# A change to a kernel

A Trainium2 kernel in raw Bass. Each change is traced through the code before it is run; then its result is given, and at the end why.

## The inputs

From the reference program:

~~~python
D_MODEL = 2048
BATCH = 1
SEQ = 256
DEPTH = 1
HEAD_DIM = 64
MIX_WIDTH = D_MODEL
SWA_WIDTH = 3 * MIX_WIDTH // 8
SWA_HEADS = SWA_WIDTH // HEAD_DIM
SWA_KV_HEADS = SWA_HEADS // 3
SWA_GROUP = SWA_HEADS // SWA_KV_HEADS
WINDOW = 128
SWA_BLOCK = 128
REL_BUCKETS = 32
REL_MAX_DIST = 128
GLA_WIDTH = 3 * MIX_WIDTH // 8
GLA_HEADS = 4
GLA_DV = GLA_WIDTH // GLA_HEADS
GLA_DK = GLA_DV // 2
GLA_LOWRANK = 16
GLA_CHUNK = 64
GATE_NORMALIZER = 16.0
GATE_LOG_MIN = -1.0
SB_WIDTH = MIX_WIDTH - SWA_WIDTH - GLA_WIDTH
SB_HEADS = SB_WIDTH // HEAD_DIM
SB_BLOCK = 128
D_FF = 4 * D_MODEL
RMS_EPS = 1e-6
NEG_INF = -1e30
PROJ_SIZES = (
    SWA_WIDTH, SWA_KV_HEADS * HEAD_DIM, SWA_KV_HEADS * HEAD_DIM,
    GLA_HEADS * GLA_DK, GLA_HEADS * GLA_DK, GLA_WIDTH, GLA_WIDTH, GLA_LOWRANK,
    SB_WIDTH, SB_WIDTH, SB_WIDTH,
)
PROJ_WIDTH = sum(PROJ_SIZES)
CTX_LEN = 256
GRID_W = 64
N_MIXERS = 3
MIXER_NA = 0
MIXER_GMLP = 1
MIXER_CONV = 2
NA_HEADS = 16
WIN_H = 8
WIN_W = 16
def setup_inputs(seed=0):
    out = dict(first_inputs(seed))
    for name, value in second_inputs(seed + 1).items():
        if name != "x":
            out[name + "_2"] = value
    return out
def setup_inputs(seed=0):
    import zlib
    import numpy as np
    out = dict(_drawn_inputs(seed))
    spreads = {}
    factors = {'swa_sinks': 4.052,
     'gla_gate_b': 4.154,
     'gla_norm': 3.685,
     'sb_out_norm': 2.789,
     'norm_mix_g_2': 8.0,
     'b_ada_2': 3.089,
     'na_q_g_2': 8.0,
     'na_k_g_2': 8.0,
     'na_rpb_2': 8.0,
     'ffn_conv_b_2': 27.274,
     'norm_ffn_g_2': 5.202}
    for name, (base, spread) in spreads.items():
        noise = np.random.default_rng([zlib.crc32(name.encode()), seed]).standard_normal(out[name].shape)
        drawn = base * np.exp(spread * noise) if base else spread * noise
        out[name] = __import__('jax').numpy.asarray(drawn.astype(out[name].dtype))
    for name, factor in factors.items():
        out[name] = (out[name] * factor).astype(out[name].dtype)
    return out
~~~

## The kernel

This version passes the check below. Parts that the changes do not touch are left out, as marked.

~~~python
import math
from contextlib import ExitStack, contextmanager
import numpy as np
import concourse.bass as bass
from concourse import mybir
F32 = mybir.dt.float32
F32R = mybir.dt.float32r
ACT = mybir.ActivationFunctionType
ALU = mybir.AluOpType
AXX = mybir.AxisListType.X
P = 128
S = 256
RT = S // P
D = 2048
KC = D // P
HD = 64
SWA_W = 768
DK, DV, LR, CH = 96, 192, 16, 64
SB_W = 512
NH, NHD = 16, 128
GRID, WIN_W = 64, 16
FFN = 5504
FC = FFN // P
# ... lines 24 to 27 left out
ADA_N = 8
CTX_G = 3
# ... lines 30 to 35 left out
RING = 4
U_IN = 0
U_OUT = U_IN + 8 * len(PANELS_IN)
U_MLP = U_OUT + 8 * 4
U_NA = U_MLP + 8 * 32
# ... lines 41 to 51 left out
def shape_constants():
# ... lines 53 to 64 left out
    first = np.clip(qc - WIN_W // 2, 0, GRID - WIN_W)
# ... lines 66 to 77 left out
C_ADAB, C_GATEB, C_CONV = 114, 210, 214
NCOLS = C_CONV + 4 * 2 * FC
NROWS_DMA = len(COLS0) + 2 + 8 + 8
AHEAD = 2
NA_SCALE = float(NHD) ** -0.5
# ... lines 83 to 90 stand in the diff
        self.eng, self.sem, self.n, self.turns = eng, sem, 0, []
    def mark(self, ins):
# ... lines 93 to 103 left out
    def loop(self, start, end, per):
        enter = self.n
        self.n = enter - start * per
        at = self.n
        with self.eng.Fori(start, end) as var:
# ... lines 109 to 111 left out
        assert self.n - at == per, f"{self.n - at} steps in a turn"
        self.n = enter + (end - start) * per
def program(nc, t, out):
    ctx = ExitStack()
    with ctx:
        def sb(name, shape, dt=F32):
            return ctx.enter_context(nc.sbuf_tensor(name, shape, dt))
        def sem(name):
            return ctx.enter_context(nc.semaphore(name))
        raw = sb("raw", [P, RING, 1024])
        whi = sb("whi", [P, RING, 1024], F32R)
# ... lines 123 to 128 stand in the diff
        mods = sb("mods", [P, 96])
        modc = sb("modc", [P, 48])
# ... lines 131 to 133 left out
        ps = ctx.enter_context(nc.psum_tensor("ps", [P, 8, 512], F32))
        G = [ps[:, 0:2, :], ps[:, 2:4, :]]
        Gf = [g.rearrange("p a b -> p (a b)") for g in G]
        X = [ps[:, 4 + b, :] for b in range(4)]
# ... lines 138 to 142 left out
        def area(first, *shape):
            n = int(np.prod(shape))
            v = arena[:, first:first + n]
            if len(shape) == 1:
                return v
            names = "abcd"[:len(shape)]
            return v.rearrange(f"p ({' '.join(names)}) -> p {' '.join(names)}",
                               **{names[i]: shape[i] for i in range(len(shape) - 1)})
        ident, ones = C("ident"), C("ones")
# ... lines 152 to 167 left out
        xs = area(0, RT, D)
# ... lines 169 to 176 left out
        ctxr = area(13056, RT, D)
# ... lines 178 to 188 left out
        ada2 = area(11520, 2, 4, TAIL_W)
        acc2 = area(14592, TAIL_W)
# ... lines 191 to 197 stand in the diff
        zz = [area(7168 + 1024 * q, 1024) for q in range(2)]
# ... lines 199 to 202 left out
        psq, rms2 = sb("psq", [P, RT, 4]), sb("rms2", [P, RT])
        fsq, fsum, frms = sb("fsq", [P, 4, 4]), sb("fsum", [P, 4]), sb("frms", [P, 3, RT])
# ... lines 205 to 208 left out
        coefs = sb("coefs", [P, 48])
        bias_dram = nc.dram_tensor("swa_bias_scratch", [12, P, S], F32, kind="Internal").ap()
        tab_dram = nc.dram_tensor("na_table_scratch", [112, GRID, P], F32, kind="Internal").ap()
        eb_dram = nc.dram_tensor("na_bias_scratch", [P, 16 * 384], F32, kind="Internal").ap()
        raw_full = [sem(f"raw_full{i}") for i in range(RING)]
        hi_done, lo_done = sem("hi_done"), sem("lo_done")
        unit_used = sem("unit_used")
        drained = [sem("drained0"), sem("drained1")]
# ... lines 217 to 219 left out
        a_f = sem("a_f")
        ss_a, rstd_ok, xs_ok, turned, a_hi, a_lo = (sem(n) for n in
# ... lines 222 to 224 left out
        lr_ok = [sem(f"lr_ok{i}") for i in range(RING)]
# ... lines 226 to 235 left out
        xs_a, xs_v = sem("xs_a"), sem("xs_v")
# ... lines 237 to 241 left out
        ctx_rs, ctx_ok = sem("ctx_rs"), sem("ctx_ok")
        cond_ok, coef_ok = sem("cond_ok"), sem("coef_ok")
# ... lines 244 to 251 left out
        D_OUT = (D0_IN + 2, D1_IN + 2)
        D_MLP = (D_OUT[0] + 16, D_OUT[1] + 16)
# ... lines 254 to 276 left out
        def _(sp):
# ... lines 278 to 301 left out
            def out_unit(n, j):
                k = 2 * ORDER_OUT[j]
                cs = slice(512 * n, 512 * n + 512) if isinstance(n, int) else bass.ds(n * 512, 512)
                wide(n * 8 + U_OUT, j, 512, w_o[:, k:k + 2, cs])
            for n in range(2):
                for j in range(8):
# ... lines 308 to 311 left out
                    for i in range(4 * (8 * n + j - 7), 4 * (8 * n + j - 6)) if 7 <= 8 * n + j < 15 else ():
                        h, half = i // 2, i % 2
                        first = (7 * h + 1 - half) * GRID * P + GRID - 1
                        src = bass.AP(tab_dram.tensor, first, [[P - 1, GRID], [GRID * P, 6], [1, GRID]])
# ... lines 316 to 330 left out
            with sp.Fori(1, 9) as i:
                for j in range(12):
                    first = (D, 0, 2 * D)[j // 4]
# ... lines 334 to 357 left out
            with sp.Fori(0, 2) as n:
                for j in range(12):
                    kk = 1 if j % 6 == 5 else 2
# ... lines 361 to 368 left out
        def _(pool):
# ... lines 370 to 391 left out
            for n in (0, 3, 1, 2):
                pool.wait_ge(turned, 8 + (EARLY if n in (0, 3) else 8))
                cs = slice(512 * n, 512 * n + 512)
                pool.dma_start(x[:, :, cs], t["x"].rearrange("b (r p) d -> p (b r) d", p=P)[:, :, cs]).then_inc(x_again, 16)
            wa = t["w_ada_2"][0].rearrange("(k p) n -> p k n", p=P)
            def ada_load(s, e, wait=True):
                if wait:
                    pool.wait_ge(ada_done, s * 8 + (e - 3))
                pool.dma_start(ada1[:, e % 4, :, :], wa[:, 2 * e:2 * e + 2, bass.ds(s * ADA_W, ADA_W)])\
                    .then_inc(ada_in[e % 4], 16)
            for e in range(4):
                ada_load(0, e, False)
# ... lines 404 to 410 left out
            pool.dma_start(nfin, bass.AP(t["norm_final"].tensor, 0, [[0, P], [1, D]])).then_inc(nf_in, 16)
            pool.dma_start(ctxr, t["ctx_2"].rearrange("b (r p) d -> p (b r) d", p=P)).then_inc(ctx_in, 16)
# ... lines 413 to 420 stand in the diff
                    pool.wait_ge(a_hi, TURN_AT[e] + 2 * at + 2)
                    pool.wait_ge(a_f, KC * n + 2 * at + 2)
# ... lines 423 to 434 stand in the diff
                    s, c = q // 4, q % 4
                    pool.wait_ge(ada_done, i * 8 + (64 + q - 1))
# ... lines 437 to 443 left out
            with pool.Fori(0, 8) as i:
# ... lines 445 to 447 left out
        def _(act):
# ... lines 449 to 479 left out
            def split(u0, j, w=1024, extra=None):
                s = j % RING
                act.wait_ge(raw_full[s], u0 * 4 + 16 * (j // RING + 1))
                if extra:
                    act.wait_ge(*extra)
                if not (isinstance(u0, int) and u0 + j < RING):
                    act.wait_ge(unit_used, u0 + (j - RING + 1))
                a, b = (v[:, s, :] for v in (whi, raw))
                if w < 1024:
                    a, b = (v.rearrange("p (k n) -> p k n", n=512)[:, 0:2, 0:w] for v in (a, b))
                act.activation(a, b, ACT.Copy).then_inc(hi_done, 1)
# ... lines 491 to 518 left out
            def evac_in(n):
# ... lines 520 to 526 left out
                elif name == "KV":
                    kk = skd.rearrange("p (c a) t -> p c a t", a=2)
# ... lines 529 to 562 left out
            def gla_a(n):
                if n == 0:
                    act.wait_ge(gla["gate"], 1)
                    for h in range(4):
                        own.mark(act.activation(g1[0:DK, h, :], X01[0:DK, S * h:S * h + S], ACT.Abs,
                                                bias=cols[0:DK, C_GATEB + h:C_GATEB + h + 1]))
# ... lines 569 to 571 left out
                if n == 8:
# ... lines 573 to 575 left out
                    last = g1[0:DK].rearrange("p h (c t) -> p h c t", t=CH)[:, :, :, CH - 1]
# ... lines 577 to 655 left out
            def mlp_up(g):
                with own.loop(0, 2, 2) as i:
                    for j in range(4, 20):
                        split(g * 64 + i * 16 + U_MLP, j)
                        if j % 8 == 3:
                            q = j // 8 - 1
                            act.wait_ge(unit_used, g * 64 + i * 16 + (U_MLP + 8 * q + 8))
                            act.activation(relu, Gf[q], ACT.Relu).then_inc(drained[q], 1)
                            act.wait_ge(drained[q], g * 4 + i + (D_OUT[q] + 1))
# ... lines 665 to 680 left out
            own.done(act.activation(rstd[:, 10:12], ssum[:, 10:12], ACT.Ln, scale=1.0 / D, bias=EPS))
            act.activation(rstd[:, 10:12], rstd[:, 10:12], ACT.Exp, scale=-0.5).then_inc(ctx_rs, 1)
            act.wait_ge(ctx_rs, 3)
            act.activation(ctxr[:, 0, :], ctxr[:, 0, :], ACT.Copy, scale=rstd[:, 10:11]).then_inc(ctx_ok, 1)
            mlp_up(3)
            junk_a = X[3]
            def final_squares(n):
                cs = slice(512 * n, 512 * n + 512)
                act.wait_ge(drained[n % 2], D_MLP[n % 2] - 1 + n // 2)
                for r in range(RT):
                    own.done(act.activation(junk_a, x[:, r, cs], ACT.Square, accum_out=fsq[:, r, n:n + 1]))
# ... lines 692 to 699 stand in the diff
            for r in range(RT):
                act.wait_ge(x3_ok, r + 1)
                own.done(act.activation(junk_a, x[:, r, cs3], ACT.Square, accum_out=fsq[:, r, 3:4]))
# ... lines 703 to 741 stand in the diff
                    act.wait_ge(n_nm, a + 1)
                    act.activation(pr[:, m % 2, :], pr[:, m % 2, :], ACT.Exp, bias=nst[:, 4 + m:5 + m],
# ... lines 744 to 750 left out
            def inv_rms(i, r):
# ... lines 752 to 754 left out
                act.activation(v, X[2], ACT.Ln, scale=1.0 / NHD, bias=EPS).then_inc(n_rs, 1)
                act.wait_ge(n_rs, i * 6 + (2 * r + 1 + AHEAD))
                act.activation(v, v, ACT.Exp, scale=-0.5).then_inc(n_rs, 1)
            def na_turn(i, first):
                u0 = i * 12 + U_NA
                for m in range(12):
                    if not (first and m == 0):
                        split(u0, m + 3)
                    if m == 0 and not first:
                        act.wait_ge(unit_used, u0)
                        act.activation(vv, Gf[1].rearrange("p (c t) -> p c t", t=S), ACT.Copy).then_inc(drained[1], 1)
                    if not first:
                        attend_a(i, m)
                    if m == 4:
                        act.wait_ge(unit_used, u0 + 4)
# ... lines 770 to 804 left out
            def conv_a(pair, q, nc_, summed):
# ... lines 806 to 808 left out
                for c in range(nc_):
                    at = C_CONV + q * FC + c
                    ins = act.activation(dst[:, S * c:S * c + S], zz[q][:, S * c:S * c + S], ACT.Identity,
                                         scale=cols[:, bass.ds(pair * 4 + (at + 4 * FC), 1)],
                                         bias=cols[:, bass.ds(pair * 4 + at, 1)])
# ... lines 814 to 847 left out
        def _(dve):
# ... lines 849 to 853 left out
            def split(u0, j, w=1024):
                s = j % RING
                dve.wait_ge(hi_done, u0 + (j + 1))
                a, b, c = wlo[:, s, :], raw[:, s, :], f(whi[:, s, :])
                if w < 1024:
                    a, b, c = (v.rearrange("p (k n) -> p k n", n=512)[:, 0:2, 0:w] for v in (a, b, c))
                dve.tensor_tensor(a, b, c, ALU.subtract).then_inc(lo_done, 1)
# ... lines 861 to 902 left out
            def evac_in(n):
                if PANELS_IN[n][0] == "KV":
                    dve.wait_ge(unit_used, 8 * n + 8)
                    dve.wait_ge(drained[0], 4)
                    kk = skd.rearrange("p (c a) t -> p c a t", a=2)
# ... lines 908 to 942 left out
            def gla_v(n):
# ... lines 944 to 958 left out
                if n == 8:
# ... lines 960 to 965 left out
                    last = b4[:, :, CH - 1:CH].to_broadcast([DK, 16, CH])
# ... lines 967 to 975 left out
                if n in (4, 5, 6):
                    c = n - 4
                    dve.wait_ge(gd["ds"], c + 1)
                    for h in range(4):
                        src = ps[0:DK, 6 + h // 2, DV * (h % 2):DV * (h % 2) + DV]
# ... lines 981 to 994 left out
                    dve.tensor_tensor(m, m, ps[p0:p0 + CH, 4:6, 0:384], ALU.add).then_inc(gd["add"], 1)
            def sb_v(part, c):
                st = C("strict").unsqueeze(1).to_broadcast([P, 2, P])
# ... lines 998 to 1105 left out
            def ada_slot(s, ks, cx):
                for k in ks:
# ... lines 1108 to 1111 left out
                    if k:
                        own.wait(1 if cx else 0)
                    own.mark(ada_term(s, k, piece, accL, 0, k == 0))
                    if cx:
# ... lines 1116 to 1121 left out
            def mlp_half(g, up, cx, last=False):
                s = g * 2 + (0 if up else 1)
# ... lines 1124 to 1130 stand in the diff
                            q = j // 8 - 1
                            if up:
                                dve.wait_ge(hid_a, g * 4 + (2 * i + q + 1))
                                dve.tensor_tensor(alo[:, 8 * i + 4 * q:8 * i + 4 * q + 4, S:2 * S],
                                                  sqr.rearrange("p (c t) -> p c t", t=S),
                                                  f(ahi[:, 8 * i + 4 * q:8 * i + 4 * q + 4, S:2 * S]), ALU.subtract)\
                                    .then_inc(hid_v, 1)
                            else:
                                if last and i + q == 2:
                                    ada_out_wide(s, cx)
# ... lines 1141 to 1146 stand in the diff
                dve.wait_ge(ada_mm, s + 1)
                if cx:
                    own.mark(dve.tensor_copy(modc[:, bass.ds(s * 6, 6)], X[0][:, 8:14]))
# ... lines 1150 to 1158 stand in the diff
            dve.wait_ge(ada_col, 2 * CTX_G)
            own.mark(dve.tensor_tensor(mods[:, 0:32], mods[:, 0:32], cols[:, C_ADAB:C_ADAB + 32], ALU.add))
            own.done(dve.tensor_tensor(modc[:, 0:32], modc[:, 0:32], cols[:, C_ADAB:C_ADAB + 32], ALU.add))
            for v, o in ((mods, 0), (modc, 16)):
                dve.scalar_tensor_tensor(out=coefs[:, o:o + 16], in0=v[:, 16:32], scalar=1.0, in1=cols[:, 32:48],
                                         op0=ALU.add, op1=ALU.mult).then_inc(coef_ok, 1)
# ... lines 1165 to 1168 left out
            dve.tensor_scalar(ctxr[:, 1, :], ctxr[:, 1, :], rstd[:, 11:12], None, ALU.mult).then_inc(ctx_ok, 1)
            dve.wait_ge(nf_in, 16)
            mlp_half(3, False, False, True)
            cs3 = slice(1536, D)
            for r in range(RT):
                ins = dve.tensor_tensor(xs[:, r, cs3], x[:, r, cs3], nfin[:, cs3], ALU.mult)
# ... lines 1175 to 1178 left out
            own.done(dve.tensor_tensor_reduce(X[2], xs[:, 1, cs3], xs[:, 1, cs3], 1.0, 0.0, ALU.mult, ALU.add, fsq[:, 3, 3:4]))
            dve.wait_ge(fsq_ok, 1)
            own.done(dve.tensor_reduce(fsum[:, :], fsq[:, :, :], AXX, ALU.add))
# ... lines 1182 to 1215 stand in the diff
                    own.mark(dve.scalar_tensor_tensor(out=x[:, r, :], in0=x[:, r, :], scalar=frms[:, 2, r:r + 1], in1=nfin,
                                                      op0=ALU.mult, op1=ALU.mult))
# ... lines 1218 to 1231 stand in the diff
                    dve.wait_ge(gb_mm, 2)
                    dve.tensor_copy(gb[:, 1536:D], X[1]).then_inc(gb_rd, 1)
# ... lines 1234 to 1266 left out
            def ada_tail(i, slot):
                ks = ([3 * slot + c for c in range(3)] if slot < 4 else [8 + slot] if slot < 8 else
# ... lines 1269 to 1280 left out
            def ada_out(i, s):
                dve.wait_ge(ada_mm, i * 2 + (ADA_N + s + 1))
                dve.tensor_copy(mods[:, bass.ds(i * 6 + (48 + 3 * s), 3)], X[1][:, 4 * s:4 * s + 3]).then_inc(ada_col, 1)
            def na_turn(i, first):
                u0 = i * 12 + U_NA
                for m in range(12):
                    if m == 0 and not first:
                        ada_out(i - 1, 1)
# ... lines 1289 to 1297 stand in the diff
                        attend_v(i, m)
                        ada_tail(i, m)
# ... lines 1300 to 1308 left out
            split(U_WO, 3)
            dve.wait_ge(ada_col, ADA_N + 16)
            own.done(dve.tensor_tensor(mods[:, 48:96], mods[:, 48:96], cols[:, C_ADAB + 48:C_ADAB + 96], ALU.add))
            dve.scalar_tensor_tensor(out=coefs[:, 32:48], in0=mods[:, 64:80], scalar=1.0, in1=cols[:, 48:64],
                                     op0=ALU.add, op1=ALU.mult).then_inc(coef_ok, 1)
# ... lines 1314 to 1323 left out
            for k in range(KC):
                dve.wait_ge(a_hi, OT_AT + k + 1)
                dve.tensor_tensor(alo[:, k, S:2 * S], oT[:, k, :], f(ahi[:, k, S:2 * S]), ALU.subtract).then_inc(a_lo, 1)
            def add_gated(n, q, used, done, count, gate, acc=G):
                dve.wait_ge(unit_used, used)
# ... lines 1329 to 1368 left out
            def hidden_lo(pair, n_local, nc_):
                dve.wait_ge(f_h, pair * 3 + (AHEAD + 2))
                dst = (slice(None), bass.ds(n_local * 4, nc_), slice(S, 2 * S))
                rows_ = cvt[:, 0:S * nc_].rearrange("p (c t) -> p c t", t=S)
# ... lines 1373 to 1407 left out
        def _(pe):
# ... lines 1409 to 1412 left out
            def terms(w_hi, w_lo, a_hi_, a_lo_, weights_left):
                for w, a in ((w_hi, a_hi_), (w_hi, a_lo_), (w_lo, a_hi_)):
                    yield (w, a) if weights_left else (a, w)
            def columns(o, j, kk, c0, k, t0, tn, start, last):
                n = o.shape[0]
                wh, wl = kn(whi, j)[:, kk, c0:c0 + n], kn(wlo, j)[:, kk, c0:c0 + n]
# ... lines 1419 to 1421 left out
            def rows(o, j, kk, c0, k, t0, start, last):
                n = o.shape[1]
                wh, wl = kn(whi, j)[:, kk, c0:c0 + n], kn(wlo, j)[:, kk, c0:c0 + n]
# ... lines 1425 to 1604 left out
            for m in range(8 * len(PANELS_IN)):
# ... lines 1606 to 1628 left out
                elif name == "BV0":
# ... lines 1630 to 1635 left out
                    ins.then_inc(unit_used, 1)
# ... lines 1637 to 1645 left out
            for n in range(4):
                q = n % 2
                pe.wait_ge(drained[q], (D0_IN, D1_IN)[q] + n // 2)
                for j in range(8):
                    if n == 0 and j == RING:
                        finish_p("turn", 1)
                    if n == 0:
                        pe.wait_ge(a_lo, TURN_AT[1] + 2 * j + 2)
                    unit_rows(U_OUT, 8 * n + j, q, 2 * ORDER_OUT[j], S, final=2 * ORDER_OUT[-1] + 1)
                    if n and j == 5:
                        turn_rows(2, x, [(drained[1 - q], (D0_IN, D1_IN)[1 - q] + (n - 1) // 2 + 1)],
                                  at_=range(2 * n - 2, 2 * n))
            def ada_sums(lat, o, ready, n=3, cx=None):
                pe.wait_ge(*ready)
                for c in range(n):
                    ins = pe.matmul(o[:, c:c + 1], lat[:, P * c:P * c + P], ones[:, 0:1], start=True, stop=True)
                if cx is not None:
# ... lines 1663 to 1669 stand in the diff
                        for j in range(8):
                            if i == 1 and q == 1 and j == 7:
                                ada_sums(accL, X[0], (ada_done, g * 16 + 8), 6, cx)
                            if first and i == 0 and q == 0:
                                pe.wait_ge(a_lo, TURN_AT[2] + 2 * j + 2)
                            unit_columns(g * 64 + (i * 16 + U_MLP), 8 * q + j, q, 4, 2 * j, 0)
                            if first and i == 0 and q == 0 and j == 0:
                                turn_rows(2, x, [(drained[1], D_OUT[1])], at_=range(6, 8))
                for i in range(2):
                    for q in range(2):
                        pe.wait_ge(drained[q], g * 4 + (i + D_OUT[q] + 2))
                        for j in range(8):
                            if q == 0 and j == 0:
                                pe.wait_ge(hid_v, g * 4 + (3 + AHEAD))
                            if q == 0 and j == 6:
                                pe.wait_ge(hid_v, g * 4 + (4 + AHEAD))
# ... lines 1686 to 1714 stand in the diff
                    hh, qb = m // 2, m % 2
                    if m == 0:
                        pe.wait_ge(n_norm, i * 3 + AHEAD)
                    pe.wait_ge(n_t, a + AHEAD)
                    if m == 0:
                        pe.wait_ge(ada_col, i * 2 + ADA_N)
# ... lines 1721 to 1731 left out
                if 2 <= m <= 5:
# ... lines 1733 to 1736 left out
                    if T == 0:
                        pe.wait_ge(drained[1], i + D_MLP[1])
# ... lines 1739 to 1744 left out
            def norm_sums(i, r):
                pe.wait_ge(n_sq, i * 2 + (1 if r < 2 else 2))
                pe.wait_ge(n_pt, i * 4 + AHEAD)
                pe.wait_ge(n_rs, i * 6 + (2 * r + AHEAD))
# ... lines 1749 to 1800 stand in the diff
                        attend_p(i, m)
                    if m in (6, 7):
                        norm_sums(i, m - 6)
                    if m == 9:
                        if first:
# ... lines 1806 to 1812 left out
            with pe.Fori(1, 8) as i:
# ... lines 1814 to 1820 left out
            with pe.Fori(0, 2) as i:
                for q in range(2):
                    pe.wait_ge(drained[q], i + D_NA[q])
                    for j in range(8):
                        if q == 0:
                            pe.wait_ge(a_lo, OT_AT + 2 * j + 2)
                        unit_rows(i * 16 + U_WO, 8 * q + j, q, 2 * j, S)
            turn_rows(5, xs, [(xs_ok, 4), (gb_rd, 6)])
            pe.wait_ge(a_lo, 7 * KC)
            def pair_units(u0, nc_, count):
                for q in range(2):
                    pe.wait_ge(drained[q], count(q))
# ... lines 1833 to 1873 left out
~~~

## The check

Each version is built for the chip and then run in the instruction-level simulator with its race detector on. The run must end, and the outputs must be finite and agree with the reference within bounds. A version can fail by a data race, a semaphore race, a deadlock, NaN or inf, wrong values, a read of memory that it has not written, or a refusal by the build. The simulator fills memory that was never written with NaN and refuses most reads of bytes that still belong to an earlier tile. The race detector takes semaphore waits and drains, with what follows from them, as order. Queue order serves between TensorE's matmuls and transposes, except in the row-tile case below; on another engine it does not order a compute instruction's write after an earlier compute instruction's read, whatever the distance. It also counts as data races, when nothing orders them, two engines on one PSUM bank and 32-partition quadrant, reads included; two matmuls from different row tiles of one tiling mode into one bank and quadrant; and two Pool instructions in which different Q7 cores both read or both write the same 16 partitions, the cores being counted from each operand's start partition. A wait on an engine's compute instruction covers its earlier compute instructions. Most reads of SBUF or PSUM bytes last written under another tensor's name are refused, padding included.

## Change 1, to the kernel above

~~~diff
--- before.py
+++ after.py
@@ -83,8 +83,7 @@
 NA_OWN = 36
 TURN_AT = [0, KC, 2 * KC, 3 * KC, 4 * KC, 6 * KC]
 OT_AT = 5 * KC
-FIRST_TAIL = {3: (0,), 4: (1,), 5: (2,), 6: (3,), 7: (4, 5), 8: (6, 7), 9: (8,), 10: (9,), 11: (10, 11)}
-MIXED = [(src, 2 * i + n) for i in range(4) for src in ("ctx", "x") for n in range(2)]
+FIRST_TAIL = {5: (0,), 6: (1,), 7: (2,), 8: (3, 4, 5), 9: (6, 7, 8), 10: (9, 10), 11: (11,)}
 ROW_NORMS = (0, 4)
 class Steps:
     def __init__(self, eng, sem):
@@ -123,6 +122,12 @@
         wlo = sb("wlo", [P, RING, 1024], F32R)
         act2 = sb("act2", [P, 2, KC, 2 * S], F32R)
         ahi, alo = act2[:, 0], act2[:, 1]
+        both = act2.rearrange("p h k t -> p h (k t)")
+        def own_rows(h, c, t0, n):
+            return act2[:, h, c, S + t0:S + t0 + n]
+        def ctx_rows(h, c, t0, n):
+            at = (512 * c + 512) % (512 * KC)
+            return both[:, h, at + t0:at + t0 + n]
         x = sb("x", [P, RT, D])
         cst = sb("cst", [P, NCONST])
         cols = sb("cols", [P, NCOLS])
@@ -191,7 +196,7 @@
         gb = area(14976, D)
         gdiag = area(4096, D)
         gdiag2, gb2 = area(9472, D), area(11520, D)
-        turned_f = area(8448, 2, 2, S)
+        turned_f, turned_c = area(8448, 2, 2, S), area(3072, 2, 2, S)
         tmp = area(4096, 1024)
         held = area(5120, 1024)
         cvt = area(6144, 1024)
@@ -413,8 +418,6 @@
             with pool.Fori(0, ADA_N - 1) as s:
                 for e in range(4, 12):
                     ada_load(s, e) if e < 8 else ada_load(s + 1, e - 8)
-            for e in range(4, 8):
-                ada_load(ADA_N - 1, e)
             def turn(e, off):
                 n = (3, 4, 5).index(e)
                 for at in range(8):
@@ -423,12 +426,24 @@
                     k = slice(2 * at, 2 * at + 2)
                     pool.tensor_tensor(alo[:, k, off:off + S], turned_f[:, at % 2],
                                        ahi[:, k, off:off + S].bitcast(F32), ALU.subtract).then_inc(a_lo, 2)
-            for s, (src, at) in enumerate(MIXED):
+            def turn_lo(e, at):
+                s = 8 * (e - 3) + at
                 pool.wait_ge(a_hi, TURN_AT[3] + 2 * s + 2)
                 pool.wait_ge(a_f, 2 * s + 2)
-                k, off = slice(2 * at, 2 * at + 2), S if src == "ctx" else 0
-                pool.tensor_tensor(alo[:, k, off:off + S], turned_f[:, s % 2], ahi[:, k, off:off + S].bitcast(F32),
-                                   ALU.subtract).then_inc(a_lo, 2)
+                if e == 3:
+                    for c in range(2):
+                        pool.tensor_tensor(ctx_rows(1, 2 * at + c, 0, S), turned_c[:, at % 2, c],
+                                           ctx_rows(0, 2 * at + c, 0, S).bitcast(F32), ALU.subtract).then_inc(a_lo, 1)
+                else:
+                    ks = slice(2 * at, 2 * at + 2)
+                    pool.tensor_tensor(alo[:, ks, S:2 * S], turned_f[:, at % 2], ahi[:, ks, S:2 * S].bitcast(F32), ALU.subtract)\
+                        .then_inc(a_lo, 2)
+            for e, steps in ((4, (0, 1)), (5, (2, 3)), (6, (4, 5)), (7, (6, 7))):
+                ada_load(ADA_N - 1, e)
+                for at in steps:
+                    turn_lo(3, at)
+            for at in range(8):
+                turn_lo(4, at)
             pool.wait_ge(x2_ok, 1)
             def attention_loads(i):
                 for q in range(8):
@@ -692,8 +707,23 @@
                 act.wait_ge(y_ok, n + 1)
                 for r in range(RT):
                     own.done(act.activation(junk_a, xs[:, r, cs], ACT.Square, accum_out=fsq[:, 2 + r, n:n + 1]))
-            for j in range(4, 36):
+            def turn_step(e, at):
+                act.wait_ge(turned, 8 * e + at + 1)
+                if e == 3 and at == 0:
+                    act.wait_ge(coef_ok, 2)
+                for c in range(2):
+                    k = 2 * at + c
+                    z = X[1 + at % 2 if e == 3 else at % 4][:, c * S:c * S + S]
+                    if e == 3:
+                        act.activation(ctx_rows(0, k, 0, S), z, ACT.Identity, scale=coefs[:, 16 + k:17 + k],
+                                       bias=modc[:, k:k + 1]).then_inc(a_hi, 1)
+                    else:
+                        act.activation(own_rows(0, k, 0, S), z, ACT.Identity, scale=coefs[:, k:k + 1],
+                                       bias=mods[:, k:k + 1]).then_inc(a_hi, 1)
+            for j in range(4, 35):
                 split(U_MLP + 3 * 64 + 32, j)
+                if j % 2 == 1 and j < 20:
+                    turn_step(3, (j - 5) // 2)
                 if j % 8 == 5 and j > 8:
                     final_squares(j // 8 - 1)
             cs3 = slice(1536, D)
@@ -703,39 +733,25 @@
             act.wait_ge(y_ok, 4)
             own.done(act.activation(junk_a, xs[:, 0, cs3], ACT.Square, accum_out=fsq[:, 2, 3:4]))
             act.sem_inc(fsq_ok, 1)
-            def mixed_step(s):
-                src, at = MIXED[s]
-                act.wait_ge(turned, 8 * 3 + s + 1)
-                for c in range(2):
-                    k = 2 * at + c
-                    z = X[s % 4][:, c * S:c * S + S]
-                    if src == "ctx":
-                        act.activation(ahi[:, k, S:2 * S], z, ACT.Identity, scale=coefs[:, 16 + k:17 + k],
-                                       bias=modc[:, k:k + 1]).then_inc(a_hi, 1)
-                    else:
-                        act.activation(ahi[:, k, 0:S], z, ACT.Identity, scale=coefs[:, k:k + 1],
-                                       bias=mods[:, k:k + 1]).then_inc(a_hi, 1)
             def scale_piece(c, dst, src, by):
                 cs = slice(512 * c, 512 * c + 512)
                 act.activation(dst[:, 0, cs], src[:, 0, cs], ACT.Copy, scale=by).then_inc(xs_a, 1)
-            act.wait_ge(coef_ok, 2)
-            mixed_step(0)
             act.wait_ge(fvar_ok, 1)
             own.done(act.activation(frms[:, 1, :], frms[:, 0, :], ACT.Ln))
             act.activation(frms[:, 1, :], frms[:, 1, :], ACT.Exp, scale=-0.5).then_inc(frms_ok, 1)
             act.wait_ge(frms_ok, 1)
             scale_piece(0, xs, xs, frms[:, 1, 0:1])
-            mixed_step(1)
-            for c in range(1, 4):
-                scale_piece(c, xs, xs, frms[:, 1, 0:1])
-                mixed_step(4 * c - 2)
-                mixed_step(4 * c - 1)
-                mixed_step(4 * c)
-                mixed_step(4 * c + 1)
+            scale_piece(1, xs, xs, frms[:, 1, 0:1])
+            split(U_NA, 3)
+            turn_step(4, 0)
+            scale_piece(2, xs, xs, frms[:, 1, 0:1])
+            turn_step(4, 1)
+            scale_piece(3, xs, xs, frms[:, 1, 0:1])
+            turn_step(4, 2)
             own.done(act.activation(frms[:, 2, :], fsum[:, 0:2], ACT.Ln, scale=1.0 / D, bias=EPS))
             act.activation(frms[:, 2, :], frms[:, 2, :], ACT.Exp, scale=-0.5).then_inc(r1_ok, 1)
-            mixed_step(14)
-            mixed_step(15)
+            for at in range(3, 8):
+                turn_step(4, at)
             def attend_a(i, m):
                 if m < 4:
                     a = i * 4 + (m - 4)
@@ -1124,7 +1140,9 @@
                 for i in range(2):
                     u0 = g * 64 + (16 * i + (U_MLP if up else U_MLP + 32))
                     for j in range(4, 20):
-                        split(u0, j)
+                        end = last and i == 1 and j == 19
+                        if not end:
+                            split(u0, j)
                         slot = 16 * i + j - 4
                         ada_slot(s, [k for k in range(16) if 27 * k // 15 == slot], cx)
                         if j % 8 == 3:
@@ -1141,6 +1159,8 @@
                                 add_scaled(i * 2 + q, q, u0 + (8 * q + 8), drained[q], last and i + q == 2)
                                 if last and i + q < 2:
                                     final_product(i * 2 + q)
+                        if last and i == 0 and j % 2 == 1:
+                            turn_step(3, (j - 5) // 2)
                 if not last:
                     ada_out_wide(s, cx)
             def ada_out_wide(s, cx):
@@ -1150,9 +1170,25 @@
                 dve.tensor_copy(mods[:, bass.ds(s * 6, 6)], X[0][:, 0:6]).then_inc(ada_col, 1)
             def final_product(n):
                 cs = slice(512 * n, 512 * n + 512)
+                if n == 2:
+                    dve.wait_ge(a_lo, TURN_AT[4])
                 dve.wait_ge(drained[n % 2], D_MLP[n % 2] - 1 + n // 2)
                 dve.tensor_tensor(xs[:, :, cs], x[:, :, cs], nfin[:, cs].unsqueeze(1).to_broadcast([P, RT, 512]), ALU.mult)\
                     .then_inc(y_ok, 1)
+            def turn_step(e, at):
+                s = 8 * (e - 3) + at
+                dve.wait_ge(a_hi, TURN_AT[3] + 2 * s + 2)
+                if at >= 2:
+                    dve.wait_ge(a_lo, TURN_AT[3] + 2 * s - 2)
+                for c in range(2):
+                    k = 2 * at + c
+                    z = X[1 + at % 2 if e == 3 else at % 4][:, c * S:c * S + S]
+                    if e == 3:
+                        dve.tensor_scalar(turned_c[:, at % 2, c, :], z, coefs[:, 16 + k:17 + k], modc[:, k:k + 1],
+                                          ALU.mult, ALU.add).then_inc(a_f, 1)
+                    else:
+                        dve.tensor_scalar(turned_f[:, at % 2, c, :], z, coefs[:, k:k + 1], mods[:, k:k + 1],
+                                          ALU.mult, ALU.add).then_inc(a_f, 1)
             with own.loop(0, CTX_G, 2 * 33) as g:
                 mlp_half(g, True, True)
                 mlp_half(g, False, True)
@@ -1182,34 +1218,20 @@
             own.done(dve.tensor_scalar(frms[:, 0, :], fsum[:, 0:2], EPS / D, EPS * EPS, ALU.mult, ALU.add))
             dve.scalar_tensor_tensor(out=frms[:, 0, :], in0=fsum[:, 2:4], scalar=1.0 / D, in1=frms[:, 0, :],
                                      op0=ALU.mult, op1=ALU.add).then_inc(fvar_ok, 1)
-            def mixed_step(s):
-                src, at = MIXED[s]
-                dve.wait_ge(a_hi, TURN_AT[3] + 2 * s + 2)
-                if s >= 2:
-                    dve.wait_ge(a_lo, TURN_AT[3] + 2 * s - 2)
-                for c in range(2):
-                    k = 2 * at + c
-                    z = X[s % 4][:, c * S:c * S + S]
-                    if src == "ctx":
-                        dve.tensor_scalar(turned_f[:, s % 2, c, :], z, coefs[:, 16 + k:17 + k], modc[:, k:k + 1],
-                                          ALU.mult, ALU.add).then_inc(a_f, 1)
-                    else:
-                        dve.tensor_scalar(turned_f[:, s % 2, c, :], z, coefs[:, k:k + 1], mods[:, k:k + 1],
-                                          ALU.mult, ALU.add).then_inc(a_f, 1)
             def scale_piece(c, dst, src, by):
                 cs = slice(512 * c, 512 * c + 512)
                 dve.tensor_scalar(dst[:, 1, cs], src[:, 1, cs], by, None, ALU.mult).then_inc(xs_v, 1)
             dve.wait_ge(coef_ok, 2)
-            mixed_step(0)
             dve.wait_ge(frms_ok, 1)
             scale_piece(0, xs, xs, frms[:, 1, 1:2])
-            mixed_step(1)
-            for c in range(1, 4):
-                scale_piece(c, xs, xs, frms[:, 1, 1:2])
-                for s in range(4 * c - 2, 4 * c + 2):
-                    mixed_step(s)
-            mixed_step(14)
-            mixed_step(15)
+            scale_piece(1, xs, xs, frms[:, 1, 1:2])
+            split(U_NA, 3)
+            turn_step(4, 0)
+            scale_piece(2, xs, xs, frms[:, 1, 1:2])
+            turn_step(4, 1)
+            scale_piece(3, xs, xs, frms[:, 1, 1:2])
+            for at in range(2, 8):
+                turn_step(4, at)
             def residual_rows():
                 dve.wait_ge(r1_ok, 1)
                 for r in range(RT):
@@ -1218,14 +1240,14 @@
                 own.wait()
                 dve.sem_inc(x2_ok, 1)
             def spread_early(m):
-                if m == 0:
+                if m == 1:
                     dve.wait_ge(ada_col, ADA_N)
                     own.done(dve.tensor_tensor(mods[:, 32:48], mods[:, 32:48], cols[:, C_ADAB + 32:C_ADAB + 48], ALU.add))
                     for c in range(KC):
                         own.mark(dve.tensor_scalar(gdiag[:, P * c:P * c + P], ident, mods[:, 32 + c:33 + c], None, ALU.mult))
                     own.wait()
                     dve.sem_inc(gb_ok, 1)
-                if m == 4:
+                if m == 5:
                     dve.wait_ge(gb_mm, 1)
                     dve.tensor_copy(gb[:, 0:1536].rearrange("p (a b) -> p a b", a=3), ps[:, 5:8, :]).then_inc(gb_rd, 1)
                 if m == 8:
@@ -1289,9 +1311,9 @@
                     if not (first and m == 0):
                         split(u0, m + 3)
                     if first:
+                        if m == 0:
+                            residual_rows()
                         spread_early(m)
-                        if m == 2:
-                            residual_rows()
                         for slot in FIRST_TAIL.get(m, ()):
                             ada_tail(i, slot)
                     else:
@@ -1663,7 +1685,18 @@
                     for c in range(n):
                         ins = pe.matmul(o[:, 8 + c:9 + c], cx[:, P * c:P * c + P], ones[:, 0:1], start=True, stop=True)
                 ins.then_inc(ada_mm, 1)
-            def mlp_turn(g, cx, first=False):
+            def ctx_step(at):
+                if at == 0:
+                    pe.wait_ge(ctx_ok, 2)
+                if at >= 2:
+                    pe.wait_ge(a_lo, TURN_AT[3] + 2 * at - 2)
+                for c in range(2):
+                    for r in range(RT):
+                        k = 2 * at + c
+                        o = X[1 + at % 2][:, c * S + P * r:c * S + P * r + P]
+                        ins = pe.transpose(o, ctxr[:, r, P * k:P * k + P], ident)
+                ins.then_inc(turned, 1)
+            def mlp_turn(g, cx, first=False, last=False):
                 for i in range(2):
                     for q in range(2):
                         pe.wait_ge(drained[q], g * 4 + (i + D_OUT[q]))
@@ -1686,29 +1719,51 @@
                             if i == 1 and q == 1 and j == 7:
                                 ada_sums(accL, X[0], (ada_done, g * 16 + 16), 6, cx)
                             unit_rows(g * 64 + (i * 16 + U_MLP + 32), 8 * q + j, q, 2 * j, S)
+                            if last and i == 0 and j % 2 == 1:
+                                ctx_step(4 * q + j // 2)
             mlp_turn(0, accC, True)
             with pe.Fori(1, CTX_G) as g:
                 mlp_turn(g, accC)
-            with pe.Fori(CTX_G, 4) as g:
-                mlp_turn(g, None)
-            def mixed_rows(steps):
-                for s in steps:
-                    src, at = MIXED[s]
-                    if s == 0:
-                        pe.wait_ge(ctx_ok, 2)
+            mlp_turn(3, None, last=True)
+            def own_steps(steps):
+                for at in steps:
+                    if at == 0:
                         pe.wait_ge(ada_col, ADA_N)
-                    if s >= 4:
-                        pe.wait_ge(a_lo, TURN_AT[3] + 2 * (s - 4) + 2)
-                    if src == "x":
-                        pe.wait_ge(xs_a, at // 2 + 1)
-                        pe.wait_ge(xs_v, at // 2 + 1)
-                    rows_ = ctxr if src == "ctx" else xs
+                    if at < 4:
+                        pe.wait_ge(a_lo, TURN_AT[4])
+                    else:
+                        pe.wait_ge(a_lo, TURN_AT[4] + 2 * at - 6)
+                    pe.wait_ge(xs_a, at // 2 + 1)
+                    pe.wait_ge(xs_v, at // 2 + 1)
                     for c in range(2):
                         for r in range(RT):
                             k = 2 * at + c
-                            o = X[s % 4][:, c * S + P * r:c * S + P * r + P]
-                            ins = pe.transpose(o, rows_[:, r, P * k:P * k + P], ident)
+                            o = X[at % 4][:, c * S + P * r:c * S + P * r + P]
+                            ins = pe.transpose(o, xs[:, r, P * k:P * k + P], ident)
                     ins.then_inc(turned, 1)
+            def half_keys(m, wh, wl, rows_, at, fresh):
+                for kk in range(4):
+                    k = 4 * m + kk
+                    for c in range(2):
+                        cs = slice(P * c, P * c + P)
+                        for y, (a, b) in enumerate(terms(wh[:, kk, cs], wl[:, kk, cs], rows_(0, k, 0, S), rows_(1, k, 0, S), True)):
+                            ins = pe.matmul(G[0][:, c, at:at + S], a, b, start=fresh and k == 0 and y == 0,
+                                            stop=k == KC - 1 and y == 2, skip_group_check=True)
+                return ins
+            def first_keys():
+                w = lambda m: (v[:, m % RING, :].rearrange("p (k n) -> p k n", n=256) for v in (whi, wlo))
+                pe.wait_ge(drained[0], D_MLP[0])
+                pe.wait_ge(a_lo, TURN_AT[4])
+                for m in range(4):
+                    pe.wait_ge(lo_done, U_NA + m + 1)
+                    half_keys(m, *w(m), ctx_rows, S, True)
+                    if m:
+                        own_steps(range(2 * m - 2, 2 * m))
+                for m in range(4):
+                    pe.wait_ge(a_lo, TURN_AT[4] + 4 * m + 4)
+                    half_keys(m, *w(m), own_rows, 0, False).then_inc(unit_used, 1)
+                    if m == 0:
+                        own_steps(range(6, 8))
             def attend_p(i, m):
                 if m < 4:
                     a = i * 4 + (m - 4)
@@ -1749,52 +1804,57 @@
                 pe.matmul(X[2], ones, nsq[:, 512 * (r % 2):512 * (r % 2) + 512], start=True, stop=True).then_inc(n_nsum, 1)
             def na_turn(i, first):
                 u0 = i * 12 + U_NA
-                for m in range(12):
+                if first:
+                    first_keys()
+                for m in range(4 if first else 0, 12):
                     part = m // 4
                     j = m % 4
                     wh, wl = (v[:, m % RING, :].rearrange("p (k n) -> p k n", n=256) for v in (whi, wlo))
-                    if m == 0 and first:
-                        mixed_rows(range(8))
-                        pe.wait_ge(drained[0], D_MLP[0])
-                    elif m == 0:
+                    if m == 0:
                         pe.wait_ge(n_norm, i * 3 + (AHEAD - 1))
                     if m == 4:
                         pe.wait_ge(n_norm, i * 3 + AHEAD)
                     if m == 8:
                         pe.wait_ge(drained[1], i + D_MLP[1])
                     pe.wait_ge(lo_done, u0 + (m + 1))
-                    if first and m < 4:
-                        pe.wait_ge(a_lo, TURN_AT[3] + 8 * (m + 1))
                     for kk in range(4):
                         k = 4 * j + kk
                         st, sp_ = k == 0, k == KC - 1
-                        if part == 0:
+                        if part == 0 and sp_:
                             for c in range(2):
                                 cs = slice(P * c, P * c + P)
-                                for y, (a, b) in enumerate(terms(wh[:, kk, cs], wl[:, kk, cs], ahi[:, k, :], alo[:, k, :], True)):
-                                    ins = pe.matmul(G[0][:, c, :], a, b, start=st and y == 0, stop=sp_ and y == 2)
+                                for rows_, at in ((own_rows, 0), (ctx_rows, S)):
+                                    for y, (a, b) in enumerate(terms(wh[:, kk, cs], wl[:, kk, cs], rows_(0, k, 0, S),
+                                                                     rows_(1, k, 0, S), True)):
+                                        ins = pe.matmul(G[0][:, c, at:at + S], a, b, start=False, stop=y == 2,
+                                                        skip_group_check=True)
+                        elif part == 0:
+                            for c in range(2):
+                                cs = slice(P * c, P * c + P)
+                                for y, (a, b) in enumerate(terms(wh[:, kk, cs], wl[:, kk, cs], both[:, 0, 512 * k + S:512 * k + 3 * S],
+                                                                 both[:, 1, 512 * k + S:512 * k + 3 * S], True)):
+                                    ins = pe.matmul(G[0][:, c, :], a, b, start=st and y == 0, stop=False, skip_group_check=True)
                         elif part == 1:
                             for c in range(2):
                                 cs = slice(P * c, P * c + P)
-                                for y, (a, b) in enumerate(terms(wh[:, kk, cs], wl[:, kk, cs], ahi[:, k, 0:S], alo[:, k, 0:S], True)):
+                                for y, (a, b) in enumerate(terms(wh[:, kk, cs], wl[:, kk, cs], own_rows(0, k, 0, S), own_rows(1, k, 0, S), True)):
                                     ins = pe.matmul(X[0][:, S * c:S * c + S], a, b, start=st and y == 0 and c == 0,
                                                     stop=sp_ and y == 2, skip_group_check=True)
                         else:
                             for r in range(4):
-                                rs = slice(P * r, P * r + P)
-                                for y, (a, b) in enumerate(terms(wh[:, kk, :], wl[:, kk, :], ahi[:, k, rs], alo[:, k, rs], False)):
+                                rows_ = ctx_rows if r >= 2 else own_rows
+                                for y, (a, b) in enumerate(terms(wh[:, kk, :], wl[:, kk, :], rows_(0, k, P * (r % 2), P),
+                                                                 rows_(1, k, P * (r % 2), P), False)):
                                     ins = pe.matmul(Gf[1][:, S * r:S * r + S], a, b, start=st and y == 0 and r % 2 == 0,
                                                     stop=sp_ and y == 2, skip_group_check=True)
                     ins.then_inc(unit_used, 1)
-                    if first and m < 2:
-                        mixed_rows(range(8 + 4 * m, 12 + 4 * m))
-                    if first and m == 3:
+                    if first and m == 4:
                         pe.wait_ge(gb_ok, 1)
                         pe.wait_ge(a_lo, OT_AT)
                         for b in range(3):
                             ins = pe.matmul(X[1 + b], ones, gdiag[:, 512 * b:512 * b + 512], start=True, stop=True)
                         ins.then_inc(gb_mm, 1)
-                    if first and m == 5:
+                    if first and m == 6:
                         pe.wait_ge(gb_rd, 1)
                         pe.matmul(X[1], ones, gdiag[:, 1536:D], start=True, stop=True).then_inc(gb_mm, 1)
                     if not first:
~~~

### Trace

1. Hunks, in order.
 - `FIRST_TAIL` starts at m=5; `MIXED` goes.
 - `both`, `own_rows`, `ctx_rows`: views of `act2`.
 - `turned_c = area(3072, 2, 2, S)`.
 - Pool: the last four `ada_load` calls interleave with `turn_lo(3, ..)`, then `turn_lo(4, ..)` (a_hi, a_f, a_lo).
 - ACT: `turn_step`; splits stop at j=34, then `split(U_NA, 3)`; banks X.
 - DVE: j=19 split skipped; `turn_step`; `final_product(2)` waits on a_lo; residual at m=0; the first two gb steps one m later.
 - PE: `ctx_step` in the last down pass, `own_steps`, `half_keys`, `first_keys`, new operand views, gb matmuls one m later.

2. Layout. `own_rows(h,c)` is columns 512c+256..512c+511 of a half of `act2`; `ctx_rows(h,c)` starts at (512c+512)%8192. c=0 gives 512..767, c=14 gives 7680..7935, c=15 wraps to 0..255. Own k and ctx k are adjacent for k≤14, so `512 * k + S:512 * k + 3 * S` holds both, ending at 7936 for k=14. For k=15 the code uses two separate matmuls. In part 2, r=0,1 use own rows and r=2,3 ctx rows, which is the old order. Every chunk is written and none overlaps.

3. Does writing ctx into the first halves hit live data? The MLP up matmuls read them (`unit_columns(..., 0)`); the down pass uses S:2S. `ctx_step` runs in the down pass, after all of g=3's up matmuls on PE. ACT writes after `turned`, and a wait on PE covers its earlier matmuls. Pool writes the lo half after a_hi and a_f, so it inherits this. Own rows overwrite the hidden halves only after `own_steps`, behind the whole down pass. Closed.

4. `turned_c` takes arena 3072..4095, which is xs row 1, columns 1024..2047. `final_product(0)` writes 0..511 and 2048..2559; `(1)` writes 512..1023 and 2560..3071: disjoint. `(2)` would hit 3072..3583, but `if n == 2: dve.wait_ge(a_lo, TURN_AT[4])` waits for 64. a_lo is 48 before and each ctx step adds 1 per c, 16 in all, so Pool has read everything. Columns 1536.. are written later on the same path. Slot reuse: at=2 waits a_lo≥50, which is step 0 finished. Other owners of these bytes during the MLP are partly in left-out lines; the passing code wrote 3072..3583 in the same pass while `ada_slot` still ran.

5. PSUM in ctx steps: X[1+at%2], banks 5 and 6. ACT reads first, DVE waits for its a_hi, and PE reuses a bank at step at after a_lo≥48+2at−2, meaning step at−2 is finished everywhere. `ada_sums` uses X[0], `junk_a` X[3]. DVE's reduction into X[2] comes after final_product(2), so after all ctx steps. First use of X[1] and X[2]: `ctx_ok` 2 comes one from ACT and one from DVE, covering earlier work on both. No bank conflict.

6. Coefficients on DVE: `dve.wait_ge(coef_ok, 2)` now stands after ctx `turn_step`. Is the read of `coefs` unordered with DVE's own write? `turn_step` first waits a_hi≥50; ACT raised that after `act.wait_ge(coef_ok, 2)`. The chain orders coefs and modc. Closed.

7. Deadlock in the last down pass.
 - PE does ctx step 0 after unit 1, 1 after unit 3, 7 after unit 15. ACT at j=5 needs unit 1 used, then turned 25: `8 * e + at + 1`, with 24 from e=0..2.
 - Pool step 0 sits behind `ada_load(7,4)`, needing ada_done 57, the first piece (k=0,1). k=1 runs at slot 27//15=1, j=5, ahead of DVE's step 0. Load 5 needs k=3 (slot 5, j=9); load 6 k=5 (slot 9, j=13); load 7 k=7 (slot 12, j=16).
 - DVE step 4 (j=13) needs Pool step 2, behind load 5: available. Step 6 (j=17) needs Pool step 4, behind load 6 (j=13): available. Step 7 (j=19) needs Pool step 5.
 - PE step 6, after unit 13, needs Pool step 4; DVE at j=13 needs only unit 9 through ACT's split.
 - ACT's `final_squares(0)` at j=13 needs DVE at j=11, which needs unit 7. `final_squares(2)` at j=29 needs final_product(2) at i=1, j=11, with ACT's ctx steps over by j=19. No cycle.

8. The moved split. Old j=35 with u0=U_MLP+224 is unit U_MLP+259; U_NA=U_MLP+256, so `split(U_NA, 3)` is the same unit. raw_full: 4·U_MLP+896+144 equals 4·U_NA+16. DVE skips exactly i=1, j=19 and repeats it. Both `na_turn`s skip m=0 when first, so no unit is lost or doubled.

9. `first_keys`. m=0,1 need lo_done U_NA+2, split before the scaling; own steps 0,1 need xs 1. Steps 2,3 need xs 2, scaled before split 3 on both engines. m=3 needs split 3, which waits only on MLP units. Steps 4,5 need xs 3, behind turn_step(4,0), whose transposes are out; and a_lo 66 and 68, own steps 0 and 1. Steps 6,7 need xs 4 and a_lo 70, 72. DVE's at=2 waits a_lo 66. Counts end at a_lo 80=OT_AT, turned 40, a_f 32, as the e=5 turn expects. No cycle.

10. Own-step banks: X[at%4]. X[0] is free after `ada_col` 8; X[1] and X[2] after a_lo 64 and xs_v; X[3], ACT's junk, after xs_a≥2. Reuse at step 4 waits 66, step 0 done by ACT, DVE and Pool. Part 1 writes X[0] at m=4, after a_lo 80.

11. Accumulation. The ctx half starts with `start` at k=0, y=0 in each of banks 0 and 1. By the Trainium skill's PSUM page, that clears the bits of the whole 2 KiB bank on the written quadrants. Own columns 0..255 then have clear bits, so the first own matmul, `fresh=False`, overwrites, and later ones add. In later turns k=0 starts all 512 columns and the k=15 pair adds. Values agree. Weights stay: `unit_used` is raised only by the own half, after the ctx half.

12. First turn's shifted work. Residual at m=0 waits r1_ok, which ACT raises after turn_step(4,2). DVE m=1 splits unit 4 (PE's own half 0 done), then gb_ok; PE needs lo_done U_NA+5 at m=4, then gb_ok: both by DVE m=1. DVE m=5 takes gb_mm 1 from PE m=4 and raises gb_rd; PE m=6 waits for it before X[1] and before `norm_sums` on X[2]. gb lands on ctxr's bytes, last read in the MLP. Pool's tail loads still follow x2_ok and its own `turn_lo(4,7)`. `FIRST_TAIL` names slots 0 to 11 once each.

13. Build: g=3 becomes a static call, as g=0 already was. Pool's new operands are SBUF, 256 columns from partition 0. DVE's new ops have one PSUM input each. `act2.rearrange` merges adjacent dims. `turn_step` is defined before the first `last` call.

14. Nothing found fails. The riskiest new access is `turned_c` inside xs, closed by final_product(2)'s wait on `TURN_AT[4]`; what remains is unseen arena owners of 3072..4095. The forecast is a pass.

Verdict before the run: it passes the check (chance of passing: 80 in 100).

### Result

The version passed the check. It also gave the right result on a Trainium2 chip.

## Why change 1 passed

A near version deadlocked:

~~~text
DeadlockException: Deadlock detected!
simulate(): machine quiescent with 15 timeline(s) still parked — deadlock:
  Core 0: DVE waits for ACT, ACT waits for PE, PE waits for PL, PL waits for DVE.
  The program has branches, so an instruction said to be still to come may never run.
  Core 0: DVE is stuck at I-5613 (EventSemaphore, just before kernel.py:1187): a_hi (Sem123) is 52 and must be >= 54. ACT I-2852 (Activation, kernel.py:718) would add 1, but ACT is stuck at it; 59 more instructions would add to it.
[cut]
~~~

From that version to this one:

~~~diff
--- before.py
+++ after.py
@@ -419,6 +419,4 @@
                 for e in range(4, 12):
                     ada_load(s, e) if e < 8 else ada_load(s + 1, e - 8)
-            for e in range(4, 8):
-                ada_load(ADA_N - 1, e)
             def turn(e, off):
                 n = (3, 4, 5).index(e)
@@ -441,6 +439,8 @@
                     pool.tensor_tensor(alo[:, ks, S:2 * S], turned_f[:, at % 2], ahi[:, ks, S:2 * S].bitcast(F32), ALU.subtract)\
                         .then_inc(a_lo, 2)
-            for at in range(8):
-                turn_lo(3, at)
+            for e, steps in ((4, (0, 1)), (5, (2, 3)), (6, (4, 5)), (7, (6, 7))):
+                ada_load(ADA_N - 1, e)
+                for at in steps:
+                    turn_lo(3, at)
             for at in range(8):
                 turn_lo(4, at)
~~~

The riskiest place is Pool's queue in the last down pass. `ada_load` waits for DVE's `ada_done`, while `turn_lo(3, at)` supplies the `a_lo` that PE's `ctx_step` needs from step 2 on.

The near version put all four loads first. Its message has DVE at `a_hi` 52, needing 54 (48 + 2·2 + 2), which is `turn_step(3, 2)` at j=9. ACT is stuck at its own step 2, short of `turned`. PE is likely at `a_lo >= 50`, which only Pool can raise. Pool likely sits at load 6, wanting `ada_done` 59. By the printed slot formula `27 * k // 15`, k=5 comes at j=13, which DVE has not reached, so the cycle closes.

Here `ada_load(ADA_N - 1, e)` alternates with two steps. Load 4 needs 57 (k=1, j=5), then steps 0 and 1 raise `a_lo` to 52. Load 5 needs 58 (k=3, j=9), before DVE's step 4 wants 54 at j=13. Load 6 is met at j=13, before step 6 wants 58 at j=17.

The rule comes from the code and the message: a queue stops at its first unmet wait, so work that others need must not stand behind a wait that they can meet only after that work.

The trace in hindsight. The forecast was right. Step 7 decided it: it paired each Pool load with the DVE trip that releases it and found no cycle. It did not rest on a wrong cause. Where `ada_done` is raised lies in left-out lines, so its link of loads to k was an inference; the message's "PL waits for DVE" fits it. Step 13 is false at "256 columns": the `turn_lo(4, at)` operand `alo[:, ks, S:2 * S]` has two chunks of 256, 512 elements per partition; only the ctx calls have 256. The simulator pass settles, for the checker, the doubt in steps 4 and 14 about unseen arena owners of 3072..4095, and the chip run gave the right result.

To carry over. When one queue holds both loads that wait on another engine and steps that this engine's progress needs, list for each load the loop trip that releases it, and check that no step needed before that trip stands behind the load.
